# Front half reworked: RMS normalisation, mixer bias and scale rows, FFN operand transposes, input load order, and PE warm-up

A Trainium2 kernel in Tile, reviewed for correctness before it was run.

## The reference

~~~python
import math
import jax, jax.numpy as jnp
from jax import lax
import numpy as np
D_MODEL = 1024
BATCH = 1
SEQ = 1024
DEPTH = 1
N_MIXERS = 4
EPS = 1e-6
POOL_WINDOWS = (2, 4, 8, 16)
POOL_GROUP = D_MODEL // len(POOL_WINDOWS)
S5_GROUP = 16
S5_GROUPS = D_MODEL // S5_GROUP
S5_STATE = 64
S5_DT_MIN = 1e-3
S5_DT_MAX = 1e-1
LRU_WIDTH = D_MODEL
LRU_BLOCKS = 4
LRU_BLOCK = LRU_WIDTH // LRU_BLOCKS
LRU_CONV = 4
LRU_C = 8.0
SB_HEADS = 16
SB_HEAD_DIM = D_MODEL // SB_HEADS
SB_Q_BLOCK = 128
FFN_HIDDEN = 2816
FFN_CONV = 3
kernel_name = "interleaved_pool_s5_rglru_stickbreak_trunk"
def n_layers_of(m):
    return len(range(m, DEPTH, N_MIXERS))
def rms_norm(x, g):
    xf = x.astype(jnp.float32)
    y = xf * lax.rsqrt(jnp.mean(xf * xf, axis=-1, keepdims=True) + EPS)
    return (y * g.astype(jnp.float32)).astype(x.dtype)
def causal_depthwise_conv(x, w, b):
    k_width = w.shape[0]
    seq = x.shape[1]
    xp = jnp.pad(x, ((0, 0), (k_width - 1, 0), (0, 0)))
    y = b
    for k in range(k_width):
        y = y + w[k] * xp[:, k:k + seq]
    return y
def linear_scan_combine(left, right):
    a_l, b_l = left
    a_r, b_r = right
    return a_r * a_l, a_r * b_l + b_r
def pool_mixer(x, w, b, scale):
    bsz, seq, _ = x.shape
    xf = x.astype(jnp.float32)
    cs = jnp.pad(jnp.cumsum(xf, axis=1), ((0, 0), (1, 0), (0, 0)))
    pos = jnp.arange(seq)
    groups = []
    for gi, w_len in enumerate(POOL_WINDOWS):
        c = cs[..., gi * POOL_GROUP:(gi + 1) * POOL_GROUP]
        lo = jnp.maximum(pos + 1 - w_len, 0)
        window_sum = c[:, 1:] - jnp.take(c, lo, axis=1)
        count = (pos + 1 - lo).astype(jnp.float32)[:, None]
        groups.append(window_sum / count - xf[..., gi * POOL_GROUP:(gi + 1) * POOL_GROUP])
    d = jnp.stack(groups, axis=2)
    y = jnp.einsum('bsgc,gcd->bsgd', d, w.astype(jnp.float32)).reshape(bsz, seq, D_MODEL) + b
    return (scale * y).astype(x.dtype)
def s5_mixer(x, lam_re, lam_im, log_dt, b_re, b_im, c_re, c_im, d_skip, w_out, b_out):
    f32 = jnp.float32
    bsz, seq, _ = x.shape
    xf = x.astype(f32)
    u = xf.reshape(bsz, seq, S5_GROUPS, S5_GROUP)
    lam = lax.complex(jnp.minimum(lam_re.astype(f32), -1e-4), lam_im.astype(f32))
    dt = jnp.exp(log_dt.astype(f32))[:, None]
    lam_bar = jnp.exp(lam * dt)
    b_bar = ((lam_bar - 1.0) / lam)[..., None] * lax.complex(b_re.astype(f32), b_im.astype(f32))
    bu = lax.complex(jnp.einsum('bsgh,gph->bsgp', u, jnp.real(b_bar)),
                     jnp.einsum('bsgh,gph->bsgp', u, jnp.imag(b_bar)))
    a = jnp.broadcast_to(lam_bar, (seq,) + lam_bar.shape)[None]
    _, states = lax.associative_scan(linear_scan_combine, (a, bu), axis=1)
    y = (jnp.einsum('bsgp,ghp->bsgh', jnp.real(states), c_re.astype(f32))
         - jnp.einsum('bsgp,ghp->bsgh', jnp.imag(states), c_im.astype(f32)))
    y = y.reshape(bsz, seq, D_MODEL) + d_skip.astype(f32) * xf
    y = jax.nn.gelu(y).astype(x.dtype)
    val, gate = jnp.split(y @ w_out + b_out, 2, axis=-1)
    return val * jax.nn.sigmoid(gate)
def rglru_mixer(x, w_in, conv_w, conv_b, w_a, b_a, w_x, b_x, lam, w_out):
    f32 = jnp.float32
    bsz, seq, _ = x.shape
    gate_branch, rec = jnp.split(x @ w_in, 2, axis=-1)
    rec = causal_depthwise_conv(rec, conv_w, conv_b).astype(f32)
    rb = rec.reshape(bsz, seq, LRU_BLOCKS, LRU_BLOCK)
    r = jax.nn.sigmoid(jnp.einsum('bsnc,ncd->bsnd', rb, w_a.astype(f32)).reshape(bsz, seq, LRU_WIDTH) + b_a)
    i = jax.nn.sigmoid(jnp.einsum('bsnc,ncd->bsnd', rb, w_x.astype(f32)).reshape(bsz, seq, LRU_WIDTH) + b_x)
    log_a = -LRU_C * r * jax.nn.softplus(-lam.astype(f32))
    a = jnp.exp(log_a)
    mult = jnp.sqrt(-jnp.expm1(2.0 * log_a))
    _, h = lax.associative_scan(linear_scan_combine, (a, mult * (i * rec)), axis=1)
    y = jax.nn.gelu(gate_branch.astype(f32)) * h
    return y.astype(x.dtype) @ w_out
def stick_breaking_mixer(x, w_qkv, q_g, k_g, w_o):
    bsz, seq, _ = x.shape
    q, k, v = jnp.split(x @ w_qkv, 3, axis=-1)
    to_heads = lambda t: t.reshape(bsz, seq, SB_HEADS, SB_HEAD_DIM).transpose(0, 2, 1, 3)
    q = rms_norm(to_heads(q), q_g)
    k = rms_norm(to_heads(k), k_g)
    v = to_heads(v)
    scale = 1.0 / math.sqrt(SB_HEAD_DIM)
    outs = []
    for start in range(0, seq, SB_Q_BLOCK):
        end = start + SB_Q_BLOCK
        kb, vb = k[:, :, :end], v[:, :, :end]
        z = jnp.einsum('bhtd,bhsd->bhts', q[:, :, start:end], kb).astype(jnp.float32) * scale
        t_pos = start + jnp.arange(SB_Q_BLOCK)[:, None]
        s_pos = jnp.arange(end)[None, :]
        mask = s_pos < t_pos
        log_1m_beta = jnp.where(mask, jax.nn.log_sigmoid(-z), 0.0)
        rest = lax.cumsum(log_1m_beta, axis=3, reverse=True) - log_1m_beta
        att = jnp.where(mask, jnp.exp(jax.nn.log_sigmoid(z) + rest), 0.0)
        outs.append(jnp.einsum('bhts,bhsd->bhtd', att.astype(v.dtype), vb))
    o = jnp.concatenate(outs, axis=2).transpose(0, 2, 1, 3).reshape(bsz, seq, D_MODEL)
    return o @ w_o
def conv_ffn(x, w_in, conv_w, conv_b, w_out):
    h = causal_depthwise_conv(x @ w_in, conv_w, conv_b)
    val, gate = jnp.split(h, 2, axis=-1)
    return (jax.nn.silu(gate) * val) @ w_out
def setup_inputs(seed: int = 0) -> dict:
    key = jax.random.key(seed)
    ks = iter(jax.random.split(key, 40))
    nrm = lambda shape, std: jax.random.normal(next(ks), shape, jnp.float32) * std
    gain = lambda shape: 1.0 + nrm(shape, 0.02)
    nA, nB, nC, nD = (n_layers_of(m) for m in range(N_MIXERS))
    G, P, H = S5_GROUPS, S5_STATE, S5_GROUP
    a0 = jax.random.uniform(next(ks), (nC, LRU_WIDTH), jnp.float32, 0.9, 0.999)
    return {
        "x": nrm((BATCH, SEQ, D_MODEL), 1.0),
        "norm_mix_g": gain((DEPTH, D_MODEL)),
        "norm_ffn_g": gain((DEPTH, D_MODEL)),
        "pool_w": nrm((nA, len(POOL_WINDOWS), POOL_GROUP, POOL_GROUP), POOL_GROUP ** -0.5),
        "pool_b": nrm((nA, D_MODEL), 0.01),
        "pool_scale": 1.0 + nrm((nA, D_MODEL), 0.1),
        "s5_lam_re": -0.5 + nrm((nA * 0 + nB, G, P), 0.01),
        "s5_lam_im": math.pi * jnp.arange(P, dtype=jnp.float32) + nrm((nB, G, P), 0.01),
        "s5_log_dt": jax.random.uniform(next(ks), (nB, G), jnp.float32, math.log(S5_DT_MIN), math.log(S5_DT_MAX)),
        "s5_b_re": nrm((nB, G, P, H), (2 * H) ** -0.5),
        "s5_b_im": nrm((nB, G, P, H), (2 * H) ** -0.5),
        "s5_c_re": nrm((nB, G, H, P), P ** -0.5),
        "s5_c_im": nrm((nB, G, H, P), P ** -0.5),
        "s5_d": nrm((nB, D_MODEL), 1.0),
        "s5_w_out": nrm((nB, D_MODEL, 2 * D_MODEL), D_MODEL ** -0.5),
        "s5_b_out": nrm((nB, 2 * D_MODEL), 0.01),
        "lru_w_in": nrm((nC, D_MODEL, 2 * LRU_WIDTH), D_MODEL ** -0.5),
        "lru_conv_w": nrm((nC, LRU_CONV, LRU_WIDTH), LRU_CONV ** -0.5),
        "lru_conv_b": nrm((nC, LRU_WIDTH), 0.01),
        "lru_w_a": nrm((nC, LRU_BLOCKS, LRU_BLOCK, LRU_BLOCK), LRU_BLOCK ** -0.5),
        "lru_b_a": nrm((nC, LRU_WIDTH), 0.01),
        "lru_w_x": nrm((nC, LRU_BLOCKS, LRU_BLOCK, LRU_BLOCK), LRU_BLOCK ** -0.5),
        "lru_b_x": nrm((nC, LRU_WIDTH), 0.01),
        "lru_lam": jnp.log(a0) - jnp.log1p(-a0),
        "lru_w_out": nrm((nC, LRU_WIDTH, D_MODEL), LRU_WIDTH ** -0.5),
        "sb_w_qkv": nrm((nD, D_MODEL, 3 * D_MODEL), D_MODEL ** -0.5),
        "sb_q_g": gain((nD, SB_HEAD_DIM)),
        "sb_k_g": gain((nD, SB_HEAD_DIM)),
        "sb_w_o": nrm((nD, D_MODEL, D_MODEL), D_MODEL ** -0.5),
        "ffn_w_in": nrm((DEPTH, D_MODEL, 2 * FFN_HIDDEN), D_MODEL ** -0.5),
        "ffn_conv_w": nrm((DEPTH, FFN_CONV, 2 * FFN_HIDDEN), FFN_CONV ** -0.5),
        "ffn_conv_b": nrm((DEPTH, 2 * FFN_HIDDEN), 0.01),
        "ffn_w_out": nrm((DEPTH, FFN_HIDDEN, D_MODEL), FFN_HIDDEN ** -0.5),
    }
def reference(x, norm_mix_g, norm_ffn_g,
              pool_w, pool_b, pool_scale,
              s5_lam_re, s5_lam_im, s5_log_dt, s5_b_re, s5_b_im, s5_c_re, s5_c_im, s5_d, s5_w_out, s5_b_out,
              lru_w_in, lru_conv_w, lru_conv_b, lru_w_a, lru_b_a, lru_w_x, lru_b_x, lru_lam, lru_w_out,
              sb_w_qkv, sb_q_g, sb_k_g, sb_w_o,
              ffn_w_in, ffn_conv_w, ffn_conv_b, ffn_w_out):
    for layer in range(DEPTH):
        m, j = layer % N_MIXERS, layer // N_MIXERS
        h = rms_norm(x, norm_mix_g[layer])
        if m == 0:
            y = pool_mixer(h, pool_w[j], pool_b[j], pool_scale[j])
        elif m == 1:
            y = s5_mixer(h, s5_lam_re[j], s5_lam_im[j], s5_log_dt[j], s5_b_re[j], s5_b_im[j],
                         s5_c_re[j], s5_c_im[j], s5_d[j], s5_w_out[j], s5_b_out[j])
        elif m == 2:
            y = rglru_mixer(h, lru_w_in[j], lru_conv_w[j], lru_conv_b[j], lru_w_a[j], lru_b_a[j],
                            lru_w_x[j], lru_b_x[j], lru_lam[j], lru_w_out[j])
        else:
            y = stick_breaking_mixer(h, sb_w_qkv[j], sb_q_g[j], sb_k_g[j], sb_w_o[j])
        x = x + y.astype(x.dtype)
        f = conv_ffn(rms_norm(x, norm_ffn_g[layer]), ffn_w_in[layer], ffn_conv_w[layer], ffn_conv_b[layer], ffn_w_out[layer])
        x = x + f.astype(x.dtype)
    return x
_drawn_inputs = setup_inputs
def setup_inputs(seed=0):
    import zlib
    import numpy as np
    out = dict(_drawn_inputs(seed))
    spreads = {}
    factors = {'norm_mix_g': 3.853, 'norm_ffn_g': 4.942, 'pool_b': 6.671, 'ffn_conv_b': 8.0}
    for name, (base, spread) in spreads.items():
        noise = np.random.default_rng([zlib.crc32(name.encode()), seed]).standard_normal(out[name].shape)
        drawn = base * np.exp(spread * noise) if base else spread * noise
        out[name] = __import__('jax').numpy.asarray(drawn.astype(out[name].dtype))
    for name, factor in factors.items():
        out[name] = (out[name] * factor).astype(out[name].dtype)
    return out
~~~

## The kernel before

This version passed the check below.

~~~python
from contextlib import ExitStack
import concourse.bass as bass
import concourse.tile as tile
from concourse import mybir
from concourse._compat import with_exitstack
F32 = mybir.dt.float32
F32R = mybir.dt.float32r
BF16 = mybir.dt.bfloat16
AF = mybir.ActivationFunctionType
ALU = mybir.AluOpType
PSUM = bass.MemoryType.PSUM
P = 128
S = 1024
D = 1024
F = 2816
NS = S // P
NK = D // P
NF = F // P
NG = 4
GRP = D // NG
WINDOWS = (2, 4, 8, 16)
HALO = 16
EPS = 1e-6
CW, CB, GM = 0, 3 * 2 * NF, 4 * 2 * NF
GF = GM + NK
NPAR = GF + NK
FAC = P
B0 = FAC + 2 * NG * HALO
BD = B0 + NG * P
NOPS_A = 3
ACT_GAIN = 7
NH = 512
NP2 = NF // 2
@with_exitstack
def trunk_kernel(ctx: ExitStack, tc: tile.TileContext, x, consts, par, rows, pool_w, w_in, w_out, out):
    nc = tc.nc
    const = ctx.enter_context(tc.tile_pool(name="const", bufs=1))
    dram = ctx.enter_context(tc.tile_pool(name="dram", bufs=1, space=bass.MemoryType.DRAM))
    ps_x = ctx.enter_context(tc.tile_pool(name="ps_x", bufs=2, space=PSUM))
    nop_a = ctx.enter_context(tc.tile_pool(name="nop_a", bufs=1))
    work = ctx.enter_context(tc.tile_pool(name="work", bufs=1))
    mid = ExitStack()
    n2_pool = mid.enter_context(tc.tile_pool(name="n2_pool", bufs=1))
    pre = ExitStack()
    pp = pre.enter_context(tc.tile_pool(name="pre", bufs=1, side="right"))
    ps_p = pre.enter_context(tc.tile_pool(name="ps_p", bufs=3, space=PSUM))
    def bank2(name):
        return ps_p.tile([P, 2 * NH], F32, tag="ps", name=name)
    def raw_tile(name):
        return work.tile([P, 2, D], F32, tag="raw", name=name, bufs=2)
    def hl_tile(name):
        return work.tile([P, 2, NH], F32R, tag="hl", name=name, bufs=7)
    def split(src, name):
        t = hl_tile(name)
        nc.scalar.activation(t[:, 0, :], src, AF.Copy)
        nc.vector.tensor_tensor(t[:, 1, :], src, t[:, 0, :].bitcast(F32), ALU.subtract)
        return t
    xs = {}
    def load_x(j):
        if j < 2 or j == NS - 1:
            xs[j] = work.tile([P, D], F32, tag="hl", name=f"x{j}", bufs=7)
        else:
            xs[j] = pp.tile([P, D], F32, tag="x", name=f"x{j}", bufs=5)
        nc.sync.dma_start(xs[j], x[j * P : (j + 1) * P, :])
    cst = pp.tile([P, BD], F32, tag="cst", name="cst")
    band = pp.tile([P, NG, P], F32, tag="band", name="band")
    x_edge = work.tile([P, D], F32, tag="ha", name="x_edge", bufs=1)
    edge_band = work.tile([P, NG, P], F32, tag="sum", name="edge_band", bufs=3)
    def affine(t, src, op, fill, base, pattern, step):
        nc.gpsimd.affine_select(out=t, in_=src, compare_op=op, fill=fill, base=base, pattern=pattern, channel_multiplier=step)
    nc.gpsimd.memset(x_edge[:HALO, :], 0.0)
    for g, w in enumerate(WINDOWS):
        e = edge_band[:, g, :].rearrange("p (j t) -> p j t", t=HALO)
        nc.gpsimd.memset(edge_band[:, g, :], 1.0 / w)
        affine(e, e, ALU.is_gt, 0.0, w - HALO, [[-HALO, NS], [-1, HALO]], 1)
        affine(e, e, ALU.is_ge, 0.0, HALO - 1, [[HALO, NS], [0, HALO]], -1)
    for g, w in enumerate(WINDOWS):
        m = band[:, g, :]
        nc.gpsimd.memset(m, 1.0 / w)
        affine(m, m, ALU.is_ge, 0.0, 0, [[1, P]], -1)
        affine(m, m, ALU.is_gt, 0.0, w, [[-1, P]], 1)
        affine(m, m, ALU.not_equal, 1.0 / w - 1.0, 0, [[1, P]], -1)
    par_sb = const.tile([P, NPAR], F32, tag="par", name="par_sb")
    wp_raw = raw_tile("wp_raw").rearrange("p a (c d) -> p (a c) d", d=GRP)
    rows_b = raw_tile("rows_b")
    scale_b, bias_b = rows_b[:, 0, :], rows_b[:, 1, :]
    load_x(0)
    nc.sync.dma_start(cst, consts)
    nc.sync.dma_start(x_edge[HALO:, :], x.rearrange("(j r) d -> j r d", r=P)[: NS - 1, P - HALO :, :])
    nc.sync.dma_start(par_sb, par)
    nc.sync.dma_start(scale_b, rows[:1, :].to_broadcast([P, D]))
    load_x(1)
    for g in range(0, NG, 2):
        nc.sync.dma_start(wp_raw[:, 2 * g : 2 * g + 4, :], pool_w[g : g + 2].rearrange("g (k p) d -> p (g k) d", p=P))
    load_x(2)
    nc.sync.dma_start(bias_b, rows[1:, :].to_broadcast([P, D]))
    for j in range(3, NS):
        load_x(j)
    eps_t = const.tile([P, 1], F32, tag="eps", name="eps_t")
    nc.vector.memset(eps_t, EPS)
    ident = cst[:, :FAC]
    fac = cst[:, FAC:B0].rearrange("p (c t) -> p c t", t=HALO)
    band0 = cst[:, B0:].rearrange("p (g s) -> p g s", s=P)
    def rstd_of(src, name):
        junk = pp.tile([P, D], BF16, tag="junk", name=f"junk_{name}")
        st = pp.tile([P, 4], F32, tag="st", name=f"st_{name}", bufs=8)
        nc.scalar.activation(junk, src, AF.Square, accum_out=st[:, 0:1])
        nc.scalar.activation(st[:, 1:2], st[:, 0:1], AF.Sqrt, bias=eps_t, scale=1.0 / D)
        nc.vector.tensor_scalar(st[:, 0:1], st[:, 0:1], 1.0 / D, EPS, op0=ALU.mult, op1=ALU.add)
        nc.vector.reciprocal(st[:, 2:3], st[:, 1:2])
        nc.vector.scalar_tensor_tensor(st[:, 3:4], st[:, 2:3], st[:, 0:1], st[:, 2:3], op0=ALU.mult, op1=ALU.mult)
        nc.vector.tensor_scalar(st[:, 3:4], st[:, 3:4], -0.5, 1.5, op0=ALU.mult, op1=ALU.add)
        nc.vector.tensor_tensor(st[:, 2:3], st[:, 2:3], st[:, 3:4], ALU.mult)
        return st[:, 2:3]
    bands, marks, stats = {}, {}, {}
    def edge_norm():
        nc.vector.tensor_scalar(edge_band, edge_band, rstd_of(x_edge, "e"), None, op0=ALU.mult)
    def mixer_norm(j):
        t = bands[j] = pp.tile([P, NG, P], F32, tag="bandr", name=f"bandr{j}", bufs=2)
        nc.vector.tensor_scalar(t, band if j else band0, stats[j], None, op0=ALU.mult)
    def windows(ps, src, weights):
        for c in range(NK):
            nc.tensor.matmul(ps[:, c * P : (c + 1) * P], src[:, c * P : (c + 1) * P], weights[:, c // 2, :], start=True, stop=True)
    bias_hl = pp.tile([P, D], F32R, tag="bias_hl", name="bias_hl")
    mean_w = pp.tile([P, P], F32R, tag="mean_w", name="mean_w")
    def mixer_bias():
        nc.vector.memset(mean_w.bitcast(F32), 2.0 / P)
        nc.vector.tensor_tensor(bias_b, bias_b, scale_b, ALU.mult)
        nc.scalar.activation(bias_hl, bias_b, AF.Copy)
        low = slice(P // 2, P)
        nc.vector.tensor_tensor(bias_hl[low, :], bias_b[low, :], bias_hl[low, :].bitcast(F32), ALU.subtract)
    edges = pp.tile([P, NK, P], F32, tag="edges", name="edges")
    def mixer_edges():
        ps = bank2("ps_edges")
        windows(ps, x_edge, edge_band)
        nc.scalar.activation(edges, ps.rearrange("p (c s) -> p c s", c=NK), AF.Copy)
    wph = pp.tile([P, 2 * NG, GRP], F32R, tag="wph", name="wph")
    wpl = pp.tile([P, 2 * NG, GRP], F32R, tag="wpl", name="wpl")
    def mixer_weights():
        for c in range(2 * NG):
            g = c // 2
            nc.vector.scalar_tensor_tensor(
                wp_raw[:, c, :], scale_b[:, g * GRP : (g + 1) * GRP], par_sb[:, GM + c : GM + c + 1], wp_raw[:, c, :], op0=ALU.mult, op1=ALU.mult
            )
            if c % 2:
                cs = slice(c - 1, c + 1)
                nc.scalar.activation(wph[:, cs, :], wp_raw[:, cs, :], AF.Copy)
                nc.vector.tensor_tensor(wpl[:, cs, :], wp_raw[:, cs, :], wph[:, cs, :].bitcast(F32), ALU.subtract)
    ds = {}
    def mixer_window(j):
        ps = bank2(f"psd{j}")
        windows(ps, xs[j], bands.pop(j))
        dh = pp.tile([P, NK, P], F32R, tag="dh", name=f"dh{j}", bufs=2)
        dl = pp.tile([P, NK, P], F32R, tag="dl", name=f"dl{j}", bufs=1)
        ps3 = ps.rearrange("p (c s) -> p c s", c=NK)
        first = ps3[:, :, :HALO]
        if j == 0:
            nc.vector.tensor_tensor(first, first, fac, ALU.mult)
        else:
            nc.vector.tensor_tensor(first, first, edges[:, :, j * HALO : (j + 1) * HALO], ALU.add)
        nc.scalar.activation(dh, ps3, AF.Copy)
        nc.vector.tensor_tensor(dl, ps3, dh.bitcast(F32), ALU.subtract)
        ds[j] = (dh, dl)
    n2s = {}
    x1_dram = dram.tile([S, D], F32, tag="x1_dram", name="x1_dram")
    def mixer_out(j):
        dh, dl = ds.pop(j)
        ps = bank2(f"psy{j}")
        for h in range(2):
            cols = slice(h * NH, (h + 1) * NH)
            for c in range(4 * h, 4 * h + 4):
                o = ps[:, c // 2 * GRP : (c // 2 + 1) * GRP]
                for i, (a, w) in enumerate(((dh, wph), (dh, wpl), (dl, wph))):
                    nc.tensor.matmul(o, a[:, c, :], w[:, c, :], start=c % 4 == 0 and i == 0, stop=False, skip_group_check=True)
            nc.tensor.matmul(ps[:, cols], mean_w, bias_hl[:, cols], start=False, stop=True, skip_group_check=True)
        x1 = xs.pop(j)
        marks[j] = nc.vector.tensor_tensor(x1, ps, x1, ALU.add).ins
        nc.sync.dma_start(x1_dram[j * P : (j + 1) * P, :], x1)
        r = rstd_of(x1, f"b{j}")
        diag = pp.tile([P, P], F32, tag="diag", name=f"diag{j}", bufs=2)
        nc.vector.tensor_scalar(diag, ident, r, None, op0=ALU.mult)
        n2s[j] = (x1, diag)
    n2f = n2_pool.tile([P, NK, S], F32, tag="n2f", name="n2f")
    nops = {}
    def nop_tile(pool, name):
        return pool.tile([P, 2, 4, NH], F32R, tag="nop", name=name, bufs=NOPS_A if pool is nop_a else 7 - NOPS_A)
    for b in ("B11", "T1", "B21"):
        nops[b] = nop_tile(nop_a, b)
    def ffn_operand(j):
        x1, diag = n2s.pop(j)
        ps = bank2(f"pst{j}")
        for c in range(NK):
            nc.tensor.matmul(ps[:, c * P : (c + 1) * P], x1[:, c * P : (c + 1) * P], diag, start=True, stop=True)
        cols = slice(j * P, (j + 1) * P)
        ps3 = ps.rearrange("p (c s) -> p c s", c=NK)
        gain = par_sb[:, GF : GF + NK]
        for c in range(ACT_GAIN):
            nc.scalar.activation(n2f[:, c, cols], ps3[:, c, :], AF.Identity, scale=gain[:, c : c + 1])
        rest = slice(ACT_GAIN, NK)
        nc.vector.tensor_tensor(n2f[:, rest, cols], ps3[:, rest, :], gain[:, rest].unsqueeze(2).to_broadcast([P, NK - ACT_GAIN, P]), ALU.mult)
        lo, hi = slice(0, 4), slice(4, 8)
        if j < NS // 2:
            split_n(nops["B11"], n2f[:, lo, cols], cols)
            split_n(nops["B21"], n2f[:, hi, cols], cols)
            return
        cols0 = slice(cols.start - NH, cols.stop - NH)
        b11, b12, b21, b22 = n2f[:, lo, cols0], n2f[:, lo, cols], n2f[:, hi, cols0], n2f[:, hi, cols]
        sub(b11, b12, b11)
        split_n(nops["T1"], b11, cols0)
        sub(b12, b22, b12)
        sub(b21, b21, b22)
    def split_n(t, src, cols=slice(None), ks=slice(None)):
        h = t[:, 0, ks, cols]
        nc.scalar.activation(h, src, AF.Copy)
        nc.vector.tensor_tensor(t[:, 1, ks, cols], src, h.bitcast(F32), ALU.subtract)
    order = [j + k * NP2 for j in range(NP2) for k in range(2)]
    raws, sums, aops = {}, {}, {}
    def load_in(n):
        raws[n] = raw_tile(f"win{n}")
        nc.sync.dma_start(raws[n], w_in[order[n]])
    def sub(out, a, b):
        nc.vector.tensor_tensor(out, a, b, ALU.subtract)
    def add(out, a, b):
        nc.vector.tensor_tensor(out, a, b, ALU.add)
    def tmp(name):
        return work.tile([P, NH], F32, tag="sum", name=name, bufs=3)
    def prep_in(n, op):
        a11, a12, a21, a22 = (raws[n][:, i, k * NH : (k + 1) * NH] for i in range(2) for k in range(2))
        if op in ("S1", "S2") and (n, "S3") not in sums:
            s3 = sums[n, "S3"] = tmp(f"S3_{n}")
            sub(s3, a11, a21)
            add(a21, a21, a22)
        if op in ("S2", "S4") and (n, "S2") not in sums:
            sums[n, "S2"] = a11
            sub(a11, a21, a11)
        if op == "S4":
            sub(a12, a12, a11)
        if op == "S3":
            src = sums[n, "S3"]
        else:
            src = {"A11": a11, "A12": a12, "S1": a21, "A22": a22, "S2": a11, "S4": a12}[op]
        aops[n, op] = split(src, f"{op}s_{n}")
        if op == "A22" and n + 2 < NF:
            load_in(n + 2)
    def product(bank, a, b, opens):
        m = 0
        for k in range(4):
            ks = slice(k * P, (k + 1) * P)
            for i, l in ((0, 0), (0, 1), (1, 0)):
                nc.tensor.matmul(bank, a[:, i, ks], b[:, l, k, :], start=opens and m == 0, stop=m == 11, skip_group_check=not opens)
                m += 1
    STEPS = {
        "P1": ("A11", "B11", "X"), "P6": ("S2", "T2", "Y"), "P5": ("S1", "T1", "Z"), "P2": ("A12", "B21", "X"),
        "P7": ("S3", "T3", "Y"), "P3": ("S4", "B22", "Z"), "P4": ("A22", "T4", "Y"),
    }
    banks, hid = {}, {}
    def small(tag, name, bufs):
        return work.tile([P, NH], F32, tag=tag, name=name, bufs=bufs)
    def step(n, p):
        a, b, z = STEPS[p]
        opens = p in ("P1", "P6", "P5")
        if opens:
            pool = ps_x if z == "X" else ps_yz
            banks[n, z] = pool.tile([P, NH], F32, tag=z, name=f"{z}{n}")
        bank = banks[n, z]
        product(bank, aops.pop((n, a)), nops[b], opens)
        tt = nc.vector.tensor_tensor
        if p == "P1":
            hid[n, "q1"] = small("q1", f"q1_{n}", 2)
            nc.scalar.activation(hid[n, "q1"], bank, AF.Copy)
        elif p == "P2":
            hid[n, "a"] = work.tile([P, S], F32, tag="ha", name=f"ha{n}", bufs=1)
            nc.scalar.activation(hid[n, "a"][:, :NH], bank, AF.Copy)
        elif p == "P6":
            hid[n, "q2"] = tmp(f"q2_{n}") if n < 2 else late.tile([P, NH], F32, tag="q2", name=f"q2_{n}", bufs=2)
            tt(hid[n, "q2"], bank, hid[n, "q1"], ALU.add)
            if n < 2:
                tt(hid[n, "a"][:, NH:], banks[n, "Z"], hid[n, "q2"], ALU.add)
        elif p == "P5":
            hid[n, "r"] = right.tile([P, NH], F32, tag="r", name=f"r_{n}", bufs=2)
            tt(hid[n, "r"], bank, hid[n, "q1"], ALU.add)
        elif p == "P7":
            hid[n, "b"] = late.tile([P, S], F32, tag="hb", name=f"hb{n}", bufs=1)
            tt(hid[n, "b"][:, NH:], bank, hid[n, "r"], ALU.add)
        elif p == "P3":
            if n >= 2:
                tt(hid[n, "a"][:, NH:], bank, hid[n, "q2"], ALU.add)
        else:
            tt(hid[n, "b"][:, :NH], bank, hid[n, "q1"], ALU.add)
    def conv(src, f, kind):
        t = late.tile([P, S], F32, tag=kind, name=f"{kind}{f}", bufs=2)
        w = [par_sb[:, CW + 3 * f + i : CW + 3 * f + i + 1] for i in range(3)]
        nc.scalar.activation(t, src, AF.Identity, bias=par_sb[:, CB + f : CB + f + 1], scale=w[2])
        nc.vector.scalar_tensor_tensor(t[:, 1:], src[:, : S - 1], w[1], t[:, 1:], op0=ALU.mult, op1=ALU.add)
        nc.vector.scalar_tensor_tensor(t[:, 2:], src[:, : S - 2], w[0], t[:, 2:], op0=ALU.mult, op1=ALU.add)
        return t
    g_dram = [dram.tile([P, S], F32, tag=f"g{j}", name=f"g_dram{j}") for j in range(NF)]
    def gated(n):
        j = order[n]
        val = conv(hid[n, "a"], j, "val")
        gate = conv(hid[n, "b"], NF + j, "gate")
        nc.scalar.activation(gate, gate, AF.Silu)
        nc.vector.tensor_tensor(val, val, gate, ALU.mult)
        nc.sync.dma_start(g_dram[j], val)
    events = [(n, p) for p in ("P1", "P2") for n in range(2)]
    events += [(n, p) for p in ("P5", "P3") for n in range(2)] + [(n, p) for n in range(2) for p in ("P6", "P7", "P4")]
    events += [(n, p) for n in range(2, NF) for p in STEPS]
    LOOK = 5
    def prep_event(k):
        if k < len(events):
            n, p = events[k]
            prep_in(n, STEPS[p][0])
    def event(k):
        if k >= 4:
            prep_event(k + LOOK)
        n, p = events[k]
        step(n, p)
        if p == "P4":
            gated(n)
    def stat(j):
        if j in xs and j not in stats:
            stats[j] = rstd_of(xs[j], f"a{j}")
    stat(0)
    for j in range(NS + 4):
        if j < NS:
            mixer_norm(j)
        if j == 0:
            edge_norm()
            stat(1)
        if 0 <= j - 1 < NS:
            mixer_window(j - 1)
        if j == 1:
            mixer_edges()
            mixer_weights()
            mixer_bias()
        if 0 <= j - 2 < NS:
            mixer_out(j - 2)
        if 0 <= j - 4 < NS:
            ffn_operand(j - 4)
        if j in (4, 6):
            load_in(j // 2 - 2)
        if 5 <= j <= 8:
            with tc.issue_after(marks[j - 2]):
                prep_event(j - 5)
        if j in (8, 10, 11):
            event((8, 10, 11).index(j))
        stat(j + 2)
        stat(j + 1)
    pre.close()
    nop_b = ctx.enter_context(tc.tile_pool(name="nop_b", bufs=1, side="right"))
    right = ctx.enter_context(tc.tile_pool(name="right", bufs=1, side="right"))
    ps_yz = ctx.enter_context(tc.tile_pool(name="ps_yz", bufs=3, space=PSUM))
    for b in ("T2", "T3", "B22", "T4"):
        nops[b] = nop_tile(nop_b, b)
    for k in range(4, 4 + LOOK):
        with tc.issue_after(marks[NS - 1]):
            prep_event(k)
    s0, s1 = slice(0, NH), slice(NH, S)
    lo, hi = slice(0, 4), slice(4, 8)
    halves = [slice(0, 2), slice(2, 4)]
    t1, t3, b22, t4 = n2f[:, lo, s0], n2f[:, lo, s1], n2f[:, hi, s1], n2f[:, hi, s0]
    event(3)
    event(4)
    for ks in halves:
        split_n(nops["B22"], b22[:, ks], ks=ks)
    event(5)
    event(6)
    for ks in halves:
        sub(b22[:, ks], b22[:, ks], t1[:, ks])
        split_n(nops["T2"], b22[:, ks], ks=ks)
    event(7)
    event(8)
    for ks in halves:
        split_n(nops["T3"], t3[:, ks], ks=ks)
    for ks in halves:
        add(t4[:, ks], t4[:, ks], t1[:, ks])
        split_n(nops["T4"], t4[:, ks], ks=ks)
    mid.close()
    late_stack = ExitStack()
    late = late_stack.enter_context(tc.tile_pool(name="late", bufs=1))
    for k in range(9, len(events)):
        event(k)
    late_stack.close()
    fin = ctx.enter_context(tc.tile_pool(name="fin", bufs=1))
    free = []
    def take(name):
        if not free:
            take.n += 1
            if take.n <= 2:
                t = raw_tile(f"blk{take.n}").rearrange("p a (b s) -> p (a b) s", s=NH)
            elif take.n <= 9:
                pool = nop_a if take.n in (3, 5, 6) else nop_b
                t = pool.tile([P, 8, NH], F32, tag="nop", name=f"blk{take.n}", bufs=NOPS_A if pool is nop_a else 7 - NOPS_A)
            else:
                return work.tile([P, NH], F32, tag="q1", name=f"blk_{name}", bufs=2)
            free.extend(t[:, i, :] for i in range(t.shape[1]))
        return free.pop(0)
    take.n = 0
    s_half = (s0, s1)
    src = {
        "A11": lambda f: g_dram[f][:, s0], "A21": lambda f: g_dram[f][:, s1],
        "A12": lambda f: g_dram[f + NP2][:, s0], "A22": lambda f: g_dram[f + NP2][:, s1],
        "B11": lambda f: w_out[f * P : (f + 1) * P, s0], "B12": lambda f: w_out[f * P : (f + 1) * P, s1],
        "B21": lambda f: w_out[(f + NP2) * P : (f + NP2 + 1) * P, s0],
        "B22": lambda f: w_out[(f + NP2) * P : (f + NP2 + 1) * P, s1],
    }
    blk = {}
    def load_block(name, f):
        t = blk[name, f] = take(f"{name}_{f}")
        nc.sync.dma_start(t, src[name](f))
    streamed = {}
    def load_stream(name, f):
        t = streamed[name, f] = fin.tile([P, NH], F32, tag="stream", name=f"{name}s_{f}", bufs=STREAMS)
        nc.sync.dma_start(t, src[name](f))
    def prep_out(p, f):
        a = {k: blk.get((k, f)) for k in ("A11", "A21", "A22", "B11", "B12", "B22")}
        if p == "P1":
            l, r = a["A11"], a["B11"]
        elif p == "P2":
            l, r = streamed.pop(("A12", f)), streamed.pop(("B21", f))
            add(a["A21"], a["A21"], a["A22"])
            sub(a["B11"], a["B12"], a["B11"])
        elif p == "P6":
            sub(a["A11"], a["A21"], a["A11"])
            l, r = a["A11"], tmp(f"oT2_{f}")
            sub(r, a["B22"], a["B11"])
        elif p == "P5":
            l, r = a["A21"], a["B11"]
        elif p == "P7":
            l, r = tmp(f"oS3_{f}"), tmp(f"oT3_{f}")
            sub(l, a["A22"], a["A11"])
            sub(r, a["B22"], a["B12"])
        elif p == "P3":
            l, r = streamed.pop(("A12", f)), a["B22"]
            sub(l, l, a["A11"])
        else:
            l, r, t2 = a["A22"], streamed.pop(("B21", f)), tmp(f"oT4_{f}")
            sub(t2, a["B22"], a["B11"])
            sub(r, r, t2)
        return split(l, f"oA{p}_{f}"), split(r, f"oB{p}_{f}")
    chains = {"P1": ("X", True), "P2": ("Y", True), "P6": ("X", True), "P5": ("Y", True), "P7": ("X", False), "P3": ("Y", False), "P4": ("X", False)}
    oevents = [(p, f) for p in chains for f in range(NP2)]
    obanks, oops, zs = {}, {}, {}
    def z_tile(name, i):
        return fin.tile([P, NH], F32, tag="z", name=f"{name}_{i}", bufs=12)
    starts = []
    def z_start(name, i, rows_, cols):
        z = zs[name, i] = z_tile(name, i)
        r = rows_ * NH + i * P
        nc.sync.dma_start(z, x1_dram[r : r + P, s_half[cols]])
        add(z, z, zs["q1", i])
    def z_add(name, set_, rows_, cols, last):
        for i in range(4):
            z = zs[name, i]
            add(z, obanks[set_, i], z)
            if last:
                r = rows_ * NH + i * P
                nc.sync.dma_start(out[r : r + P, s_half[cols]], z)
    for f in range(NP2):
        load_block("A11", f)
        load_block("B11", f)
    todo = [(name, f) for f in range(NP2) for name in ("A21", "A22", "B12", "B22")]
    OLOOK, TAIL, STREAMS = 2, 3, 4
    SLOOK = OLOOK + STREAMS // 2 - 1
    for k in range(-SLOOK, len(oevents)):
        p, f = oevents[k + SLOOK] if k + SLOOK < len(oevents) else (None, 0)
        for name in {"P2": ("A12", "B21"), "P3": ("A12",), "P4": ("B21",)}.get(p, ()):
            load_stream(name, f)
        if k < -OLOOK:
            continue
        if k + OLOOK < len(oevents):
            e = oevents[k + OLOOK]
            for _ in range(2 if e[0] in ("P1", "P2") else 0):
                load_block(*todo.pop(0))
            oops[e] = prep_out(*e)
        if k < 0:
            continue
        p, f = oevents[k]
        set_, opens = chains[p]
        if f == 0 and opens:
            for i in range(4):
                tag = ("XXYY" if set_ == "X" else "YZZZ")[i]
                pool = ps_x if tag == "X" else ps_yz
                obanks[set_, i] = pool.tile([P, NH], F32, tag=tag, name=f"o{p}{i}")
        if k >= len(oevents) - TAIL:
            if f < NP2 - 1:
                continue
            steps = [(i, g) for i in range(4) for g in range(NP2 - TAIL, NP2)]
        else:
            steps = [(i, f) for i in range(4)]
        for i, g in steps:
            a, b = oops[p, g]
            for m, (u, v) in enumerate(((0, 0), (0, 1), (1, 0))):
                nc.tensor.matmul(
                    obanks[set_, i], a[:, u, i * P : (i + 1) * P], b[:, v, :],
                    start=opens and g == 0 and m == 0, stop=g == NP2 - 1 and m == 2, skip_group_check=not opens,
                )
        if starts and f >= 4:
            z_start(*starts.pop(0))
        if f == NP2 - 1:
            if p == "P1":
                for i in range(4):
                    zs["q1", i] = z_tile("q1", i)
                    nc.scalar.activation(zs["q1", i], obanks["X", i], AF.Copy)
                starts = [("z11", i, 0, 0) for i in range(4)]
            elif p == "P2":
                z_add("z11", "Y", 0, 0, True)
                starts = [("z12", i, 0, 1) for i in range(4)]
            elif p == "P6":
                z_add("z12", "X", 0, 1, False)
                starts = [("z22", i, 1, 1) for i in range(4)]
            elif p == "P5":
                z_add("z22", "Y", 1, 1, False)
            elif p == "P7":
                z_add("z22", "X", 1, 1, True)
                starts = [("z21", i, 1, 0) for i in range(4)]
            elif p == "P3":
                z_add("z12", "Y", 0, 1, True)
            else:
                z_add("z21", "X", 1, 0, True)
def constants():
    import numpy as np
    r, t, h = np.arange(P)[:, None], np.arange(P), np.arange(HALO)
    blocks = [np.eye(P)]
    blocks += [np.tile(w / np.minimum(h + 1, w), (P, 2)) for w in WINDOWS]
    inside = [(r > t - w) & (r <= t) for w in WINDOWS]
    blocks += [(m - np.eye(P) * np.minimum(t + 1, w)) / w for m, w in zip(inside, WINDOWS)]
    return np.concatenate(blocks, axis=1).astype(np.float32)
def kernel(**inputs):
    import numpy as _np
    import concourse.bacc as _bacc
    import concourse.tile as _tile
    from concourse import mybir as _mybir
    from concourse.bass_utils import run_bass_kernel_spmd as _run
    a = {k: _np.asarray(v) for k, v in inputs.items()}
    columns = lambda v, n: v.reshape(n, P).T
    conv_w = a["ffn_conv_w"][0].reshape(3, 2 * NF, P).transpose(2, 1, 0).reshape(P, 3 * 2 * NF)
    arrays = {
        "x": a["x"][0],
        "consts": constants(),
        "par": _np.concatenate(
            [conv_w, columns(a["ffn_conv_b"][0], 2 * NF), columns(a["norm_mix_g"][0], NK), columns(a["norm_ffn_g"][0], NK)], axis=1
        ),
        "rows": _np.stack([a["pool_scale"][0], a["pool_b"][0]]),
        "pool_w": a["pool_w"][0],
        "w_in": a["ffn_w_in"][0].reshape(NK, P, 2, NF, P).transpose(3, 1, 2, 0, 4).reshape(NF, P, 2, D),
        "w_out": a["ffn_w_out"][0],
    }
    arrays = {f"in_{k}_dram": _np.ascontiguousarray(v) for k, v in arrays.items()}
    nc = _bacc.Bacc("TRN2", target_bir_lowering=False, num_devices=1)
    args = [
        nc.dram_tensor(k, v.shape, _mybir.dt.from_np(v.dtype), kind="ExternalInput").ap() for k, v in arrays.items()
    ]
    args.append(nc.dram_tensor("out_0_dram", (S, D), F32, kind="ExternalOutput").ap())
    with _tile.TileContext(nc) as tc:
        trunk_kernel(tc, *args)
    r = _run(nc, [arrays], core_ids=[0])
    return r.results[0]["out_0_dram"].reshape(1, S, D)
~~~

## The change

The change shortens the phase before the FFN matmuls. The RMS factor becomes `t/(t²+s)`, with the constant 2√D folded into the window bands and the FFN gain row. Scale and gain are broadcast by ones-matmuls, and the bias becomes a two-row F32R operand. The FFN norm is applied on token rows, so plain PE transposes yield the operand, which is split straight from PSUM. The first two mixer blocks use whole F32 matmuls so they need not wait for the weight split, and dummy matmuls keep the PE busy during the first loads.

~~~diff
--- before.py
+++ after.py
@@ -20,16 +20,18 @@
 GRP = D // NG
 WINDOWS = (2, 4, 8, 16)
 HALO = 16
 EPS = 1e-6
+FOLD = 2 * D**0.5
 CW, CB, GM = 0, 3 * 2 * NF, 4 * 2 * NF
 GF = GM + NK
 NPAR = GF + NK
 FAC = P
 B0 = FAC + 2 * NG * HALO
 BD = B0 + NG * P
 NOPS_A = 3
-ACT_GAIN = 7
+XBUFS = 3
+WHOLE = 2
 NH = 512
 NP2 = NF // 2
 @with_exitstack
 def trunk_kernel(ctx: ExitStack, tc: tile.TileContext, x, consts, par, rows, pool_w, w_in, w_out, out):
@@ -59,9 +61,9 @@
     def load_x(j):
         if j < 2 or j == NS - 1:
             xs[j] = work.tile([P, D], F32, tag="hl", name=f"x{j}", bufs=7)
         else:
-            xs[j] = pp.tile([P, D], F32, tag="x", name=f"x{j}", bufs=5)
+            xs[j] = pp.tile([P, D], F32, tag="x", name=f"x{j}", bufs=XBUFS)
         nc.sync.dma_start(xs[j], x[j * P : (j + 1) * P, :])
     cst = pp.tile([P, BD], F32, tag="cst", name="cst")
     band = pp.tile([P, NG, P], F32, tag="band", name="band")
     x_edge = work.tile([P, D], F32, tag="ha", name="x_edge", bufs=1)
@@ -70,145 +72,182 @@
         nc.gpsimd.affine_select(out=t, in_=src, compare_op=op, fill=fill, base=base, pattern=pattern, channel_multiplier=step)
     nc.gpsimd.memset(x_edge[:HALO, :], 0.0)
     for g, w in enumerate(WINDOWS):
         e = edge_band[:, g, :].rearrange("p (j t) -> p j t", t=HALO)
-        nc.gpsimd.memset(edge_band[:, g, :], 1.0 / w)
+        nc.gpsimd.memset(edge_band[:, g, :], FOLD / w)
         affine(e, e, ALU.is_gt, 0.0, w - HALO, [[-HALO, NS], [-1, HALO]], 1)
         affine(e, e, ALU.is_ge, 0.0, HALO - 1, [[HALO, NS], [0, HALO]], -1)
     for g, w in enumerate(WINDOWS):
         m = band[:, g, :]
-        nc.gpsimd.memset(m, 1.0 / w)
+        nc.gpsimd.memset(m, FOLD / w)
         affine(m, m, ALU.is_ge, 0.0, 0, [[1, P]], -1)
         affine(m, m, ALU.is_gt, 0.0, w, [[-1, P]], 1)
-        affine(m, m, ALU.not_equal, 1.0 / w - 1.0, 0, [[1, P]], -1)
+        affine(m, m, ALU.not_equal, FOLD / w - FOLD, 0, [[1, P]], -1)
     par_sb = const.tile([P, NPAR], F32, tag="par", name="par_sb")
     wp_raw = raw_tile("wp_raw").rearrange("p a (c d) -> p (a c) d", d=GRP)
-    rows_b = raw_tile("rows_b")
-    scale_b, bias_b = rows_b[:, 0, :], rows_b[:, 1, :]
+    rows_raw = raw_tile("rows_raw")
+    row_sb = rows_raw[:1, 0, :]
+    rows8, bias8 = (rows_raw[:NK, 1, i * NH : i * NH + 2 * P].rearrange("k (r p) -> k r p", p=P) for i in range(2))
+    bias8 = bias8.bitcast(F32R)
+    bias_hl = pp.tile([2, D], F32R, tag="bias_hl", name="bias_hl")
+    idle = pp.tile([P, NH], BF16, tag="junk", name="idle")
+    nc.vector.memset(idle, 0.0)
+    idle_ps = bank2("idle_ps")[:, :NH]
+    def keep_warm(n):
+        for _ in range(n):
+            nc.tensor.matmul(idle_ps, idle[:, :P], idle, start=True, stop=True)
+    keep_warm(8)
+    nc.sync.dma_start(row_sb, rows[:1, :])
+    nc.sync.dma_start(rows8, rows.rearrange("r (k p) -> k r p", p=P))
     load_x(0)
     nc.sync.dma_start(cst, consts)
-    nc.sync.dma_start(x_edge[HALO:, :], x.rearrange("(j r) d -> j r d", r=P)[: NS - 1, P - HALO :, :])
     nc.sync.dma_start(par_sb, par)
-    nc.sync.dma_start(scale_b, rows[:1, :].to_broadcast([P, D]))
-    load_x(1)
     for g in range(0, NG, 2):
         nc.sync.dma_start(wp_raw[:, 2 * g : 2 * g + 4, :], pool_w[g : g + 2].rearrange("g (k p) d -> p (g k) d", p=P))
-    load_x(2)
-    nc.sync.dma_start(bias_b, rows[1:, :].to_broadcast([P, D]))
-    for j in range(3, NS):
+    b8 = rows8[:, 1, :]
+    nc.vector.tensor_tensor(b8, b8, rows8[:, 0, :], ALU.mult)
+    nc.scalar.activation(bias8[:, 0, :], b8, AF.Copy)
+    nc.vector.tensor_tensor(bias8[:, 1, :], b8, bias8[:, 0, :].bitcast(F32), ALU.subtract)
+    for l in range(2):
+        nc.sync.dma_start(bias_hl[l : l + 1, :].bitcast(F32), bias8[:, l, :].bitcast(F32))
+    load_x(1)
+    for j in range(NS - 1):
+        nc.sync.dma_start(x_edge[HALO * (j + 1) : HALO * (j + 2), :], x[(j + 1) * P - HALO : (j + 1) * P, :])
+    for j in range(2, 2 + XBUFS):
         load_x(j)
     eps_t = const.tile([P, 1], F32, tag="eps", name="eps_t")
-    nc.vector.memset(eps_t, EPS)
+    nc.vector.memset(eps_t, D * EPS)
+    warm = pp.tile([P, 1], F32, tag="warm", name="warm")
+    nc.scalar.activation(warm, eps_t, AF.Sqrt)
     ident = cst[:, :FAC]
     fac = cst[:, FAC:B0].rearrange("p (c t) -> p c t", t=HALO)
     band0 = cst[:, B0:].rearrange("p (g s) -> p g s", s=P)
+    marks = {}
     def rstd_of(src, name):
         junk = pp.tile([P, D], BF16, tag="junk", name=f"junk_{name}")
         st = pp.tile([P, 4], F32, tag="st", name=f"st_{name}", bufs=8)
         nc.scalar.activation(junk, src, AF.Square, accum_out=st[:, 0:1])
-        nc.scalar.activation(st[:, 1:2], st[:, 0:1], AF.Sqrt, bias=eps_t, scale=1.0 / D)
-        nc.vector.tensor_scalar(st[:, 0:1], st[:, 0:1], 1.0 / D, EPS, op0=ALU.mult, op1=ALU.add)
-        nc.vector.reciprocal(st[:, 2:3], st[:, 1:2])
-        nc.vector.scalar_tensor_tensor(st[:, 3:4], st[:, 2:3], st[:, 0:1], st[:, 2:3], op0=ALU.mult, op1=ALU.mult)
-        nc.vector.tensor_scalar(st[:, 3:4], st[:, 3:4], -0.5, 1.5, op0=ALU.mult, op1=ALU.add)
-        nc.vector.tensor_tensor(st[:, 2:3], st[:, 2:3], st[:, 3:4], ALU.mult)
-        return st[:, 2:3]
-    bands, marks, stats = {}, {}, {}
+        marks[name] = nc.scalar.activation(st[:, 1:2], st[:, 0:1], AF.Sqrt, bias=eps_t).ins
+        nc.vector.tensor_scalar(st[:, 0:1], st[:, 0:1], D * EPS, None, op0=ALU.add)
+        nc.vector.scalar_tensor_tensor(st[:, 3:4], st[:, 1:2], st[:, 1:2], st[:, 0:1], op0=ALU.mult, op1=ALU.add)
+        nc.vector.reciprocal(st[:, 2:3], st[:, 3:4])
+        return st[:, 1:2], st[:, 2:3]
+    def normed(out, src, r):
+        return nc.vector.tensor_scalar(out, src, r[0], r[1], op0=ALU.mult, op1=ALU.mult).ins
+    bands, stats = {}, {}
     def edge_norm():
-        nc.vector.tensor_scalar(edge_band, edge_band, rstd_of(x_edge, "e"), None, op0=ALU.mult)
+        marks["edge"] = normed(edge_band, edge_band, rstd_of(x_edge, "e"))
     def mixer_norm(j):
         t = bands[j] = pp.tile([P, NG, P], F32, tag="bandr", name=f"bandr{j}", bufs=2)
-        nc.vector.tensor_scalar(t, band if j else band0, stats[j], None, op0=ALU.mult)
+        marks[f"band{j}"] = normed(t, band if j else band0, stats[j])
     def windows(ps, src, weights):
         for c in range(NK):
             nc.tensor.matmul(ps[:, c * P : (c + 1) * P], src[:, c * P : (c + 1) * P], weights[:, c // 2, :], start=True, stop=True)
-    bias_hl = pp.tile([P, D], F32R, tag="bias_hl", name="bias_hl")
-    mean_w = pp.tile([P, P], F32R, tag="mean_w", name="mean_w")
-    def mixer_bias():
-        nc.vector.memset(mean_w.bitcast(F32), 2.0 / P)
-        nc.vector.tensor_tensor(bias_b, bias_b, scale_b, ALU.mult)
-        nc.scalar.activation(bias_hl, bias_b, AF.Copy)
-        low = slice(P // 2, P)
-        nc.vector.tensor_tensor(bias_hl[low, :], bias_b[low, :], bias_hl[low, :].bitcast(F32), ALU.subtract)
+    ones = pp.tile([P, P], F32R, tag="ones", name="ones")
+    nc.vector.memset(ones.bitcast(F32), 1.0)
+    scale_b = []
+    for h in range(2):
+        t = ps_x.tile([P, NH], F32, tag="X", name=f"scale{h}")
+        nc.tensor.matmul(t, ones[:1, :].bitcast(F32), row_sb[:, h * NH : (h + 1) * NH], start=True, stop=True)
+        scale_b += [t[:, :GRP], t[:, GRP:]]
+    keep_warm(2)
     edges = pp.tile([P, NK, P], F32, tag="edges", name="edges")
     def mixer_edges():
         ps = bank2("ps_edges")
         windows(ps, x_edge, edge_band)
         nc.scalar.activation(edges, ps.rearrange("p (c s) -> p c s", c=NK), AF.Copy)
     wph = pp.tile([P, 2 * NG, GRP], F32R, tag="wph", name="wph")
     wpl = pp.tile([P, 2 * NG, GRP], F32R, tag="wpl", name="wpl")
-    def mixer_weights():
-        for c in range(2 * NG):
-            g = c // 2
+    def mixer_weights(cs):
+        for c in cs:
             nc.vector.scalar_tensor_tensor(
-                wp_raw[:, c, :], scale_b[:, g * GRP : (g + 1) * GRP], par_sb[:, GM + c : GM + c + 1], wp_raw[:, c, :], op0=ALU.mult, op1=ALU.mult
+                wp_raw[:, c, :], scale_b[c // 2], par_sb[:, GM + c : GM + c + 1], wp_raw[:, c, :], op0=ALU.mult, op1=ALU.mult
             )
-            if c % 2:
-                cs = slice(c - 1, c + 1)
-                nc.scalar.activation(wph[:, cs, :], wp_raw[:, cs, :], AF.Copy)
-                nc.vector.tensor_tensor(wpl[:, cs, :], wp_raw[:, cs, :], wph[:, cs, :].bitcast(F32), ALU.subtract)
-    ds = {}
+    def split_weights():
+        for c in range(0, 2 * NG, 2):
+            cs = slice(c, c + 2)
+            nc.scalar.activation(wph[:, cs, :], wp_raw[:, cs, :], AF.Copy)
+            nc.vector.tensor_tensor(wpl[:, cs, :], wp_raw[:, cs, :], wph[:, cs, :].bitcast(F32), ALU.subtract)
+    def gain_rows():
+        spread = work.tile([P, NK, P], F32, tag="hl", name="spread", bufs=7)
+        gain = par_sb[:, GF : GF + NK].unsqueeze(2).to_broadcast([P, NK, P])
+        nc.vector.tensor_tensor(spread, ident[:, None, :].to_broadcast([P, NK, P]), gain, ALU.mult)
+        ps = bank2("ps_gain")
+        flat = spread.rearrange("p k s -> p (k s)")
+        for h in range(2):
+            cols = slice(h * NH, (h + 1) * NH)
+            nc.tensor.matmul(ps[:, cols], ones.bitcast(F32), flat[:, cols], start=True, stop=True)
+        gain_b = work.tile([P, D], F32, tag="ha", name="gain_b", bufs=1)
+        nc.scalar.activation(gain_b, ps, AF.Copy, scale=FOLD)
+        return gain_b
+    ds, gains = {}, []
     def mixer_window(j):
         ps = bank2(f"psd{j}")
         windows(ps, xs[j], bands.pop(j))
+        if j == 1:
+            mixer_edges()
         dh = pp.tile([P, NK, P], F32R, tag="dh", name=f"dh{j}", bufs=2)
-        dl = pp.tile([P, NK, P], F32R, tag="dl", name=f"dl{j}", bufs=1)
         ps3 = ps.rearrange("p (c s) -> p c s", c=NK)
         first = ps3[:, :, :HALO]
         if j == 0:
-            nc.vector.tensor_tensor(first, first, fac, ALU.mult)
+            marks["first"] = nc.vector.tensor_tensor(first, first, fac, ALU.mult).ins
         else:
             nc.vector.tensor_tensor(first, first, edges[:, :, j * HALO : (j + 1) * HALO], ALU.add)
+        if j < WHOLE:
+            dh = dh.bitcast(F32)
+            marks[f"whole{j}"] = nc.scalar.activation(dh, ps3, AF.Copy).ins
+            ds[j] = [(dh, wp_raw)]
+            return
+        dl = pp.tile([P, NK, P], F32R, tag="dl", name=f"dl{j}", bufs=1)
         nc.scalar.activation(dh, ps3, AF.Copy)
         nc.vector.tensor_tensor(dl, ps3, dh.bitcast(F32), ALU.subtract)
-        ds[j] = (dh, dl)
+        ds[j] = [(dh, wph), (dh, wpl), (dl, wph)]
     n2s = {}
     x1_dram = dram.tile([S, D], F32, tag="x1_dram", name="x1_dram")
     def mixer_out(j):
-        dh, dl = ds.pop(j)
+        terms = ds.pop(j)
         ps = bank2(f"psy{j}")
         for h in range(2):
             cols = slice(h * NH, (h + 1) * NH)
             for c in range(4 * h, 4 * h + 4):
                 o = ps[:, c // 2 * GRP : (c // 2 + 1) * GRP]
-                for i, (a, w) in enumerate(((dh, wph), (dh, wpl), (dl, wph))):
+                for i, (a, w) in enumerate(terms):
                     nc.tensor.matmul(o, a[:, c, :], w[:, c, :], start=c % 4 == 0 and i == 0, stop=False, skip_group_check=True)
-            nc.tensor.matmul(ps[:, cols], mean_w, bias_hl[:, cols], start=False, stop=True, skip_group_check=True)
+            nc.tensor.matmul(ps[:, cols], ones[:2, :], bias_hl[:, cols], start=False, stop=True, skip_group_check=True)
         x1 = xs.pop(j)
         marks[j] = nc.vector.tensor_tensor(x1, ps, x1, ALU.add).ins
         nc.sync.dma_start(x1_dram[j * P : (j + 1) * P, :], x1)
-        r = rstd_of(x1, f"b{j}")
-        diag = pp.tile([P, P], F32, tag="diag", name=f"diag{j}", bufs=2)
-        nc.vector.tensor_scalar(diag, ident, r, None, op0=ALU.mult)
-        n2s[j] = (x1, diag)
+        n2s[j] = (x1, rstd_of(x1, f"b{j}"))
+    def ffn_norm(j):
+        x1, r = n2s[j]
+        n2 = n2s[j] = pp.tile([P, D], F32, tag="n2", name=f"n2_{j}", bufs=2)
+        nc.vector.tensor_tensor(r[1], r[0], r[1], ALU.mult)
+        nc.vector.scalar_tensor_tensor(n2, x1, r[1], gains[0], op0=ALU.mult, op1=ALU.mult)
     n2f = n2_pool.tile([P, NK, S], F32, tag="n2f", name="n2f")
     nops = {}
     def nop_tile(pool, name):
         return pool.tile([P, 2, 4, NH], F32R, tag="nop", name=name, bufs=NOPS_A if pool is nop_a else 7 - NOPS_A)
     for b in ("B11", "T1", "B21"):
         nops[b] = nop_tile(nop_a, b)
     def ffn_operand(j):
-        x1, diag = n2s.pop(j)
+        n2 = n2s.pop(j)
         ps = bank2(f"pst{j}")
         for c in range(NK):
-            nc.tensor.matmul(ps[:, c * P : (c + 1) * P], x1[:, c * P : (c + 1) * P], diag, start=True, stop=True)
+            nc.tensor.transpose(ps[:, c * P : (c + 1) * P], n2[:, c * P : (c + 1) * P], ident)
         cols = slice(j * P, (j + 1) * P)
         ps3 = ps.rearrange("p (c s) -> p c s", c=NK)
-        gain = par_sb[:, GF : GF + NK]
-        for c in range(ACT_GAIN):
-            nc.scalar.activation(n2f[:, c, cols], ps3[:, c, :], AF.Identity, scale=gain[:, c : c + 1])
-        rest = slice(ACT_GAIN, NK)
-        nc.vector.tensor_tensor(n2f[:, rest, cols], ps3[:, rest, :], gain[:, rest].unsqueeze(2).to_broadcast([P, NK - ACT_GAIN, P]), ALU.mult)
         lo, hi = slice(0, 4), slice(4, 8)
         if j < NS // 2:
-            split_n(nops["B11"], n2f[:, lo, cols], cols)
-            split_n(nops["B21"], n2f[:, hi, cols], cols)
+            split_n(nops["B11"], ps3[:, lo, :], cols)
+            split_n(nops["B21"], ps3[:, hi, :], cols)
+            nc.scalar.activation(n2f[:, :, cols], ps3, AF.Copy)
             return
         cols0 = slice(cols.start - NH, cols.stop - NH)
-        b11, b12, b21, b22 = n2f[:, lo, cols0], n2f[:, lo, cols], n2f[:, hi, cols0], n2f[:, hi, cols]
+        b11, b12, b21, b22 = n2f[:, lo, cols0], ps3[:, lo, :], n2f[:, hi, cols0], n2f[:, hi, cols]
+        nc.scalar.activation(b22, ps3[:, hi, :], AF.Copy)
         sub(b11, b12, b11)
         split_n(nops["T1"], b11, cols0)
-        sub(b12, b22, b12)
+        sub(n2f[:, lo, cols], b22, b12)
         sub(b21, b21, b22)
     def split_n(t, src, cols=slice(None), ks=slice(None)):
         h = t[:, 0, ks, cols]
         nc.scalar.activation(h, src, AF.Copy)
@@ -324,18 +363,33 @@
     for j in range(NS + 4):
         if j < NS:
             mixer_norm(j)
         if j == 0:
+            stat(1)
             edge_norm()
-            stat(1)
         if 0 <= j - 1 < NS:
             mixer_window(j - 1)
+        if j == 0:
+            mixer_weights(range(4))
         if j == 1:
-            mixer_edges()
-            mixer_weights()
-            mixer_bias()
-        if 0 <= j - 2 < NS:
+            with tc.issue_after(marks["first"]):
+                mixer_weights(range(4, 8))
+            with tc.issue_after(marks["edge"]):
+                mixer_out(0)
+        if 1 <= j - 2 < NS:
             mixer_out(j - 2)
+            ffn_norm(j - 2)
+        if j == 2:
+            with tc.issue_after(marks["edge"]):
+                gains.append(gain_rows())
+            ffn_norm(0)
+        if j == 2:
+            with tc.issue_after(marks["edge"]), tc.issue_after(marks["e"]):
+                split_weights()
+        if j in (4, 5):
+            load_x(j + 1)
+        if j == 4:
+            load_x(NS - 1)
         if 0 <= j - 4 < NS:
             ffn_operand(j - 4)
         if j in (4, 6):
             load_in(j // 2 - 2)
@@ -523,9 +577,9 @@
     r, t, h = np.arange(P)[:, None], np.arange(P), np.arange(HALO)
     blocks = [np.eye(P)]
     blocks += [np.tile(w / np.minimum(h + 1, w), (P, 2)) for w in WINDOWS]
     inside = [(r > t - w) & (r <= t) for w in WINDOWS]
-    blocks += [(m - np.eye(P) * np.minimum(t + 1, w)) / w for m, w in zip(inside, WINDOWS)]
+    blocks += [(m - np.eye(P) * np.minimum(t + 1, w)) / w * FOLD for m, w in zip(inside, WINDOWS)]
     return np.concatenate(blocks, axis=1).astype(np.float32)
 def kernel(**inputs):
     import numpy as _np
     import concourse.bacc as _bacc
~~~

## The check

The check is the build for the chip, then a run in the instruction-level simulator with its race detector on. The run must end, and the outputs must be finite and agree with the reference within bounds. The ways it can end:

A. it passes
B. a data race: two accesses to the same memory (SBUF, PSUM or DRAM) that nothing orders, a PSUM bank conflict among them
C. a semaphore race: a wait that different increments can meet, or an increment or clear that is not ordered with a wait and can change what the wait sees
D. deadlock or hang: instructions wait on each other for ever, whether the build finds the cycle, the simulator stops, or the run times out
E. NaN or inf turns up in an output or on the way
F. wrong values: finite, but they differ from the reference by more than the check allows
G. a read of memory that was never written or still holds another tile's data, or an access out of bounds
H. the build refuses the kernel: no space, an operand or instruction that the hardware rules do not allow, or a check of the builder such as low-precision accumulation
I. the chip stops the program with an error

## The review, before the run

**Norm algebra.** `st3 = t*t + (s + D*EPS)`, so `t/st3 ≈ 1/(2√s')`. Multiplying by `FOLD = 64 = 2√1024` gives `1/√(mean+eps)`, and the error in `t` enters only at second order. FOLD appears once on each path: `memset(m, FOLD / w)`, the diagonal `FOLD / w - FOLD`, `edge_band`, `band0` in `constants()`, and `scale=FOLD` in `gain_b`. Zero rows of `x_edge` give t ≈ 0.032, which is finite.

**SBUF.** `pp` loses 8192 B (x slots 5→3) and 1024 B (`diag`). It gains 8192 B (`n2`, two slots) and 32 B (`warm`). The total falls from about 70400 to 69408 B per partition, so the pool still fits. `idle` fits inside the larger `junk` slot.

**PSUM.** `ps_p` has three two-bank slots and `ps_x` two banks, eight in all. The "ps" order is idle_ps, psd0, psy0, psd1, ps_edges, ps_gain, psd2, psy1, and so on. psd1 holds its slot while waiting for `edges`, and another slot is free for ps_edges. `scale0/1` leave the X banks after `mixer_weights(range(4, 8))`, long before `event(0)` at j=8.

**Slot waits that look circular.**
- `n2` has two slots, and n2_2 (j=4) is coded before `ffn_operand(0)`. Its first write waits for the transposes of n2_0, which need only pst0, and pst0 does not depend on n2_2.
- x5 waits for x2, which is free after `ffn_norm(2)`. psd5 comes at j=6, after pst0. x6 waits for x3, n2_3 and pst1, all ahead of psd6.
- `junk` has one slot. `idle` leaves after `keep_warm(2)`, which needs only the `idle` memset and the `idle_ps` tile. The order b2, a5, b3, a7, a6 has no back edge.
- `dl` still has one slot: dl3 waits for psy2's matmuls, as before.
- `ha`: x_edge is last read in `mixer_edges` inside `mixer_window(1)`, before `gain_rows()`. `gain_b` is last read at j=9, and ha0 first written at j=11.
- `raw`: `wp_raw` is last read by `mixer_out(1)` at j=3; `load_in(0)` is at j=4.

**Issue order.** `marks["edge"]`, `marks["e"]` and `marks["first"]` exist before their blocks. None of the three depends on what is placed after it.

**Statistics.** `stats[4]` is made at j=2, `stats[5]` at j=4, and `stats[7]` and `stats[6]` at j=5. Each precedes its `mixer_norm`.

**Whole blocks.** `dh.bitcast(F32)` pairs with F32 `wp_raw`. The F32R bias matmul joins the same bank with `start=False`. The Trainium skill's PSUM page says a first matmul clears the written bits of the whole bank, so c=2 overwrites and later terms add. `ones[:2]` sums the high and low bias rows.

**FFN operand.** F32 transposes go to F32 PSUM. T1 = b12−b11, T3 = b22−b12 and b21−b22 match the earlier algebra. Every `n2f` region read later is written, and each DVE instruction has one PSUM tensor input. `spread` summed by ones yields g[k·128+s] in every row.

**Least trusted: the bias relayout DMA.** `bias_hl[l : l + 1, :]` is [1,1024] and `bias8[:, l, :]` is [8,128]. Element counts agree and row-major order gives k·128+p. The earlier version already passed with [112,1024] against [7,16,1024], so unequal shapes are accepted. Both sides are bitcast to F32; the skill's DMA page reserves casts, including any float32r destination, for the GpSimd path. The `mean_w` memset wrote an F32R operand through an F32 view, but that is no precedent for a DMA that does so. The nested `issue_after` is new, but its two marks are on different engines.

**Race surface.** All SBUF and PSUM accesses are through Tile tiles. The seven x_edge loads write disjoint partitions 16–127, and the memset writes 0–15.

Chances: A 84%, B 2%, C 1%, D 4%, E 1%, F 2%, G 2%, H 4%, I 0%.

Forecast: A

## The result

The version passed the check. It also gave the right result on a Trainium2 chip.

## Why

The version passed the check and gave the right result on the chip. No variant with a part left out is shown, so what follows rests on the code. Every slip named is not run.

**Scale of the norm.** With `t = sqrt(s + D*EPS)`, `rstd_of` returns `t` and `1/(t*t + s + D*EPS)`. Their product is about `1/(2*sqrt(s + D*EPS))`, and `FOLD = 2 * D**0.5` turns it into the reference's factor. A relative error e in `t` leaves only about e²/2. The fold must appear exactly once on each path. It is in both `memset` values, in `FOLD / w - FOLD`, in `band0` through `* FOLD` in `constants()`, and in `scale=FOLD` for `gain_b`. Leaving it out of `constants()` would shrink the mixer's window term for block 0 by 64.

**One PSUM input per Vector instruction.** The FFN operand is now taken from `ps3`. For the later token blocks, `nc.scalar.activation(b22, ps3[:, hi, :], AF.Copy)` puts `b22` in SBUF, so `sub(n2f[:, lo, cols], b22, b12)` has one PSUM input. The Trainium skill's "PSUM — Partial Sum Buffer" page says a second PSUM input reads as zeros without an error. Taking `b22` straight from `ps3` would have broken that rule, and would also have left `n2f[:, hi, s1]`, read later as `b22`, unwritten.

**Three x slots.** x2, x3 and x4 are loaded first. At j=4 `mixer_out(2)` and `ffn_norm(2)` stand before `load_x(5)`, and at j=5 the same pair for block 3 stands before `load_x(6)`. The readers of the old tile, its store to `x1_dram` included, are therefore coded first, and Tile supplies the waits. `stat(5)` runs at the end of j=4, `stat(7)` and `stat(6)` at the end of j=5. Moving `load_x(6)` one trip later would make the guard `if j in xs` skip block 6, and `mixer_norm(6)` would find no `stats[6]` at build time.

**Edges inside the window.** In `mixer_window(1)`, `mixer_edges()` stands before the add that reads `edges`. psd1 holds a slot of `ps_p` while ps_edges needs another. There are three slots, and psd0 and psy0 are released without `edges`. Placing the call after the add would make the add read a tile not yet written.

**n2.** n2_2 is written by `ffn_norm(2)` at j=4, coded before `ffn_operand(0)`, the last reader of n2_0. The waiter stands ahead of the reader it needs. Those transposes need n2_0, `ident` and a PSUM slot. The slots ahead of them are released by the psd and psy evacuations, none of which needs n2_2. The finished build shows that no slot cycle was found.

**The hl tag.** x0, x1, `spread` and x7 share seven slots with the split operands. x0 and `spread` are last read at j=2, x1 at j=3. By j=8 x7 and four operands are live, five of seven.

**Mixer output bank.** For blocks 0 and 1 the terms are `(dh, wp_raw)` in F32, and the F32R bias matmul adds with `start=False`. The first matmul of each bank clears its written bits, the second group of columns overwrites, and the bias adds. `ones[:2, :]` sums the high and low bias rows.

The evidence does not settle whether `keep_warm`, the two whole-F32 blocks or the late loads save time, since no timing is shown.

## On a chip

A simulator pass alone leaves open any effect of the array's clock gate that `keep_warm` addresses. The chip run shown gave the right result, which settles correctness for that run; on speed nothing is shown.

## The review in hindsight

The forecast of A was right. The deciding steps were the norm algebra with its list of every place FOLD enters, and the slot walk under "Slot waits that look circular", where waiters were set against the readers of their slots.

Three real gaps remain. The `hl` tag was not counted, although `spread` now uses it and the x7 load moved to j=4; the count is five live tiles of seven at j=8. "x5 waits for x2, which is free after `ffn_norm(2)`" leaves out the store to `x1_dram`, which also reads that tile; it is coded earlier, so the conclusion stands. "None of the three depends on what is placed after it" was asserted without a trace: "first" needs psd0 and `fac`, while "e" and "edge" need `x_edge`, `edge_band`, `eps_t` and the junk slot.

The place named least trusted, the bias relayout DMA, held. Its precedent from the version before supports the acceptance of unequal shapes, though the source there was in DRAM and not in SBUF.

## What to carry to other kernels

When a constant is folded out of a norm, list every path that consumes the norm and count the constant once on each, host-built tables included. When an operand moves from SBUF to PSUM, recheck each Vector instruction for a second PSUM input, and check that every region read later is still written. When buffers are cut and loads moved into the loop, find the trip in which each old tile has its last reader, stores included, and the trip that first needs the new one.
